# A change to a kernel

A Trainium2 kernel in raw Bass. Each change is traced through the code before it is run; then its result is given, and at the end why.

## The inputs

From the reference program:

~~~python
D_MODEL = 1024
BATCH = 1
SEQ = 256
DEPTH = 1
GRID_W = 64
CTX_LEN = 256
M_HEADS = 8
M_QK_DIM = 64
M_V_DIM = 128
M_QK = M_HEADS * M_QK_DIM
M_V = M_HEADS * M_V_DIM
M_CHUNK = 64
H_HEADS = 8
H_K_DIM = 128
H_V_DIM = 128
H_K = H_HEADS * H_K_DIM
H_V = H_HEADS * H_V_DIM
H_CHUNK = 16
FFN_HIDDEN = 2816
N_MOD = 9
EPS = 1e-6
PROJ_SIZES = (M_QK, M_QK, M_V, M_V, 2 * M_HEADS, 2 * M_HEADS,
              H_K, 2 * H_K, H_V, H_V, D_MODEL, D_MODEL)
DEPTH_2 = 2
D_FF = 2816
NSA_HEADS = 8
NSA_GROUPS = 2
NSA_HPG = NSA_HEADS // NSA_GROUPS
NSA_DH = 64
CMP_BLOCK = 32
CMP_STRIDE = 16
CMP_HIDDEN = 256
SEL_BLOCK = 64
SEL_TOPN = 16
WINDOW = 512
Q_BLOCK = 64
GLA_HEADS = 4
GLA_DK = 128
GLA_DV = 256
GLA_RANK = 16
GLA_TAU = 16.0
GLA_CHUNK = 64
REL_BUCKETS = 32
REL_MAX_DIST = 1024
NEG = -1e30
D_IN = sum(W_IN_SPLITS)
_drawn_inputs = setup_inputs
def setup_inputs(seed=0):
    out = dict(first_inputs(seed))
    for name, value in second_inputs(seed + 1).items():
        if name != "x":
            out[name + "_2"] = value
    return out
def setup_inputs(seed=0):
    import zlib
    import numpy as np
    out = dict(_drawn_inputs(seed))
    spreads = {}
    factors = {'mlstm_norm': 4.247,
     'hgrn_lb_logits': 5.844,
     'hgrn_norm': 2.743,
     'cmp_pos_k_2': 4.309,
     'gla_a_b_2': 2.905,
     'ffn2_norm': 3.015}
    for name, (base, spread) in spreads.items():
        noise = np.random.default_rng([zlib.crc32(name.encode()), seed]).standard_normal(out[name].shape)
        drawn = base * np.exp(spread * noise) if base else spread * noise
        out[name] = jnp.asarray(drawn.astype(out[name].dtype))
    for name, factor in factors.items():
        out[name] = (out[name] * factor).astype(out[name].dtype)
    return out
~~~

## The kernel

This version passes the check below. Parts that the changes do not touch are left out, as marked.

~~~python
import math
import numpy as np
import concourse.bass as bass
from concourse import mybir
from contextlib import ExitStack
F32 = mybir.dt.float32
F32R = mybir.dt.float32r
I32 = mybir.dt.int32
ALU = mybir.AluOpType
ACT = mybir.ActivationFunctionType
AX = mybir.AxisListType
P = 128
D = 1024
KD = D // P
S = 256
ST = S // P
F = 2816
FT = F // P
N = 512
CW = 4
FIRST = 16512
SLOTS = 4
# ... lines 23 to 25 left out
MOD_STEPS = 18
# ... lines 27 to 29 left out
def build(nc, t, out):
    ctx = ExitStack()
    with ctx:
# ... lines 33 to 46 left out
        X = sb("X", [P, 2 * ST, D])
# ... lines 48 to 59 left out
        rstd = sb("rstd", [P, 4])
        diag = sb("diag", [P, 4, P])
# ... lines 62 to 94 left out
        both = room(4096, 2, 2, S)
# ... lines 96 to 116 left out
        part = room(4096, 4, N)
# ... lines 118 to 137 left out
        rows = xn[:, :, :].rearrange("p a b -> p (a b)")
# ... lines 139 to 229 left out
        pair = [ctx.enter_context(nc.psum_tensor(f"pair{i}", [P, 2, N], F32)) for i in range(4)]
        bank = [pair[i // 2][:, i % 2, :] for i in range(8)]
# ... lines 232 to 276 left out
        resid = sem("residual_updated")
# ... lines 278 to 288 left out
        rstd_done = sem("rstd_on_diagonal")
        x_turned = sem("normalized_turned")
        x_whole = sem("normalized_whole")
        x_split = sem("normalized_split")
# ... lines 293 to 371 left out
        NCH = t["stream"].shape[0]
# ... lines 373 to 398 left out
        QUAD = KD
# ... lines 400 to 425 left out
        def _(sp):
            for j in range(SLOTS):
                sp.dma_start(ring[:, j], t["stream"][j]).then_inc(loaded[j], 16)
            turns, whole = NCH // SLOTS, (QUAD + MOD_STEPS + 2) // SLOTS + 1
# ... lines 430 to 445 left out
        def _(pe):
            c = Count()
            owed = []
            def mm(o, l, r, start, stop, inc=None):
                m = pe.matmul(o, l, r, start=start, stop=stop)
                if inc is not None:
                    m.then_inc(inc, 1)
                elif owed:
                    m.then_inc(owed.pop(), 1)
# ... lines 455 to 461 left out
            def mm3(o, lh, ll, wl, wh, start, stop, inc=None):
                mm(o, lh, wl, start, False)
                mm(o, ll, wh, False, False)
                mm(o, lh, wh, False, stop, inc)
            def group_tile(n, ch, first, last, lhs, width, rows=P, i=None, cper=0, nper=0):
                bank_wait(n, i, nper)
                for k in range(KD):
                    if first and k % CW == 0:
# ... lines 470 to 473 left out
                    elif last and k == CW - 1:
                        inc = read[ch % SLOTS]
                    mm(acc[n % 4][0:rows, 0:width], lhs(k), ring[:, (ch + k // CW) % SLOTS, k % CW, 0:width],
                       k == 0, k == KD - 1, inc)
                if last:
                    owed.append(read[(ch + 1) % SLOTS])
            def quad_part(q, k, w, inc=None):
                groups = 2 * len(MODS[q])
                for g in range(groups):
                    mm(bank[4 + q % 2][32 * g:32 * g + 32, :], scT[:, k, :], w[:, g, :], k == 0, k == KD - 1,
                       inc if g == groups - 1 else None)
            def quad_sum(q):
# ... lines 486 to 490 left out
                for r, i, v in sums:
                    for j in range(2):
                        g = 2 * i + j
                        mm(bank[4 + q % 2][32 * g:32 * g + 32, :], unit[:, 32 * r:32 * r + 32], v[:, j, :], r == 0,
# ... lines 495 to 504 left out
            def modulation():
                pe.wait_ge(consts, FIRST_CONSTS)
                pe.wait_ge(sc_done, 1)
                for k in range(KD):
                    if k == KD - 2:
                        norm_wide(range(0, 2))
                    chunk_wait(c.chunk)
                    quad_part(0, k, ring[:, c.chunk % SLOTS], mod_full if k == KD - 1 else None)
                    owed.append(read[c.chunk % SLOTS])
# ... lines 514 to 520 left out
            def norm_wide(slices=range(KD)):
                for k in slices:
                    if k == 6 and slices.start:
                        pe.wait_ge(mod_kept, 1)
                    for t_ in range(4):
                        if k == 0:
                            pe.wait_ge(rstd_done, c.rstd + t_ + 1)
                        m = pe.matmul(bank[k][:, t_ * P:(t_ + 1) * P], X[:, t_, k * P:(k + 1) * P],
                                      diag[:, t_, :], start=True, stop=True)
                        if owed and t_ == 0:
                            m.then_inc(owed.pop(), 1)
                    m.then_inc(x_turned, 1)
# ... lines 533 to 538 stand in the diff
                        if h == 0:
                            pe.wait_ge(rstd_done, c.rstd + t_ + 1)
                        for j in range(4):
                            k = 4 * h + j
                            m = pe.matmul(norm_bank(t_, h)[:, j * P:(j + 1) * P], X[:, t_, k * P:(k + 1) * P],
                                          diag[:, t_, :], start=True, stop=True)
                            if owed and j == 0:
                                m.then_inc(owed.pop(), 1)
                        m.then_inc(x_turned, 1)
                c.rstd += 2
                c.split += 4
            def turn_raw(kind, q, at):
                h, t_ = divmod(q, 2)
                if kind == "down":
                    pe.wait_ge(resid, at + q + 1)
                else:
                    pe.wait_ge(evac[(at + q) % 4], (at + q) // 4 + 1)
                for j in range(4):
                    k = 4 * h + j
                    m = pe.transpose(raw_bank(kind, q)[:, j * P:(j + 1) * P], X[:, t_, k * P:(k + 1) * P], ident[:, :])
                    if owed and j == 0:
                        m.then_inc(owed.pop(), 1)
                m.then_inc(x_turned, 1)
            def ffn(nt, raw=None, raw_next=False, double=False, bias=False):
                block_chunk.append(c.chunk)
                T = nt * P
                if raw is None:
# ... lines 566 to 570 left out
                def root_row():
                    for t_ in range(2):
                        pe.wait_ge(rstd_done, c.rstd + t_ + 1)
                        mm(bank[5][:, t_ * P:(t_ + 1) * P], ones[:, 0:P], diag[:, t_, :], True, True,
                           root_full if t_ else None)
                    c.rstd += 2
                def raw_start():
                    c.split += 4
                    c.raw += 1
                    for part in range(2):
                        for f in range(2):
                            if f == 0:
                                pe.wait_ge(x_split, c.split - 2 + 2 * part)
                            if part == 0 and f:
# ... lines 585 to 587 left out
                            up_steps(f, f, [(half, range(CW * part, CW * part + CW)) for half in range(2)])
                            if part:
                                owed.append(read[(c.chunk + f) % SLOTS])
                                if f == int(double):
                                    root_row()
                            elif f == 0:
                                turn_raw(raw[0], 3, raw[1])
                def up_tile(j, f):
# ... lines 596 to 601 left out
                    elif f == 0:
                        steps = [(half, range(k, k + CW)) for k in (0, CW) for half in range(2)]
                    elif f == SUMMED_WITHIN and nt == 4:
# ... lines 605 to 608 left out
                    owed.append(read[(c.chunk + j) % SLOTS])
                def up_steps(j, f, steps):
                    for half, ks in steps:
                        if f == 0 and half == 0 and raw is None:
                            pe.wait_ge(x_split, c.split - (KD - max(ks.stop, 2) if nt == 4 else 2 - ks.start // 2))
                        o = pair[f % 2][:, half, :]
                        for k in ks:
                            wl, wh = weights(j, 2 * k + half, P)
# ... lines 617 to 629 left out
                def down_tile(j, i):
                    low_wait(j)
                    fs = (2 * i, 2 * i + 1)
# ... lines 633 to 637 left out
                    pe.wait_ge(gl4_done if nt == 4 else g_done, c.f + fs[last_chunk] + 1)
                    passes = [(f, t_, n) for f in fs for n in range(2) for t_ in range(nt)] if not last_chunk else \
                             [(f, t_, n) for n in range(2) for t_ in range(nt) for f in fs]
                    for f, t_, n in passes:
# ... lines 642 to 644 left out
                        if nt == 4 and f == 0 and n == 1 and t_ == 0:
                            pe.wait_ge(prod4_done, c.f + FT)
                        wl, wh = weights(j, 2 * (f % 2) + n, N)
# ... lines 648 to 668 left out
                c.resid += 2 * nt
                if nt == 2:
                    c.f += FT
                c.block += 1
            def down(nt, kt, src):
                for n in range(2):
                    for k in range(kt):
# ... lines 676 to 679 left out
                        for t_ in range(nt):
# ... lines 681 to 685 left out
                            elif q % CW == CW - 1 and t_ == nt - 1:
# ... lines 687 to 689 left out
                            if k == kt - 1 and q % CW == CW - 1 and t_ == nt - 1:
                                owed.append(read[ch % SLOTS])
# ... lines 692 to 696 left out
            def dense_tokens(groups, tiles, src, width=N):
                for g in range(groups):
                    for n, t_ in enumerate(tiles):
# ... lines 700 to 709 left out
            def dense_features(lo, hi, jobs=(0, 1, 2, 3), rows=P):
                for m, j in enumerate(jobs):
                    bank_wait(c.acc)
                    last = m == len(jobs) - 1
                    for k in range(KD):
# ... lines 715 to 717 left out
                        mm(acc[c.acc % 4][0:rows, 0:hi - lo],
                           ring[:, (c.chunk + k // CW) % SLOTS, k % CW, j * P:j * P + rows], xT[:, k, lo:hi],
                           k == 0, k == KD - 1, inc)
                    c.acc += 1
                owed.append(read[(c.chunk + 1) % SLOTS])
                c.chunk += 2
            def flips(src, u, ready=None, value=None):
                if ready is not None:
# ... lines 726 to 734 left out
            def mlstm():
                both = (xT_r, xTl_r)
                mix_chunk.append(c.chunk)
                c.mix = 0
                def gates():
                    pe.wait_ge(wg_split, 2)
                    for k in range(KD):
# ... lines 742 to 748 stand in the diff
                side_pair(both, last=False)
                pre_settled((7,))
                pe.wait_ge(rows_c, 2)
                for n in range(4):
                    mm(misc[1][:, n * 40:(n + 1) * 40], gr[:, n * P:(n + 1) * P], ident[0:40, 0:40], True, True)
                pe.wait_ge(em_done, 1)
# ... lines 755 to 757 left out
                def scores(h):
                    if h:
                        pe.wait_ge(p_done, 2 * h)
                    for n in range(4):
                        for i in range(2):
                            b = bank[score_banks[i][n // 2]]
# ... lines 764 to 784 left out
                for s in range(H):
# ... lines 786 to 789 left out
                    side_pair(both, (2, 3) if s in (0, 2) else (0, 1), last=s != 1, early=first_values if s == 1 else None)
                values(H - 1)
                side_pair(both, between=lambda: flips(Hm, 0, hm_half, 1))
# ... lines 793 to 799 left out
            def quad(src, between, raw_next=False):
                turned = c.tr + 2
                for part_ in range(2):
                    for i in range(4):
                        g, t_ = divmod(i, 2)
                        n, ts_ = c.acc + i, slice(t_ * P, (t_ + 1) * P)
                        if (part_, i) in between:
                            between[part_, i]()
                        if part_ == 0:
                            bank_wait(n)
                        if i == 0:
                            pe.wait_ge(tr_out, turned - 2 + 2 * part_)
                        for k in range(CW):
                            wl, wh = mix_weights(CW * (2 * part_ + g) + k, slice(0, N), t_ == 0)
                            k_, last = CW * part_ + k, part_ == 1 and k == CW - 1
                            whole = src[0][part_] if type(src[0]) is list else src[0]
                            mm3(acc[n % 4], whole[:, k_, ts_], src[1][:, k_, ts_], wl, wh, k_ == 0, last,
                                acc_full if last else None)
                        if t_:
                            owed.append(read[(c.chunk + 2 * part_ + g) % SLOTS])
# ... lines 820 to 824 left out
            def feature_part(part_, jobs, span):
                for j in jobs:
# ... lines 827 to 830 left out
                    for k in range(CW * part_, CW * part_ + CW):
                        wl, wh = mix_weights(k, slice(j * P, (j + 1) * P), j == jobs[0])
# ... lines 833 to 835 left out
            def token_part(part_, tiles):
                for t_ in tiles:
# ... lines 838 to 840 left out
                    for k in range(CW * part_, CW * part_ + CW):
                        wl, wh = mix_weights(k, slice(0, N), t_ == tiles[0])
# ... lines 843 to 922 left out
            def hgrn():
                pe.wait_ge(permuted, 1)
                def beside(hg, l):
# ... lines 926 to 929 left out
                    elif hg == 0:
# ... lines 931 to 936 left out
                for hg in range(2):
# ... lines 938 to 944 left out
                    for l in range(LEVELS):
                        for d in range(2):
                            level(hg, l, d)
                        beside(hg, l)
# ... lines 949 to 955 left out
            def bias_toeplitz():
                pe.wait_ge(bias_dma, 32)
                pe.matmul(bank[7][0:H, 0:RW], table, onehot, start=True, stop=True).then_inc(bias_rows, 1)
# ... lines 959 to 962 left out
            def mix_weights(k, cols, wait, apart=1):
                m, slot = c.mix + k // CW * apart, (c.chunk + k // CW * apart) % SLOTS
                if wait and k % 2 == 0:
                    pe.wait_ge(mix_low_ready, 2 * split_before(len(mix_chunk) - 2, m) + k % CW // 2 + 1)
                at = slice(k % CW * N + cols.start, k % CW * N + cols.stop)
                return ring_r[:, slot].rearrange("p a b -> p (a b)")[:, at], mix_high(len(mix_chunk) - 2, m)[:, at]
            def group_done():
                owed.append(read[(c.chunk + 1) % SLOTS])
                c.chunk += 2
                c.mix += 2
            def pre_bank():
                if c.pre >= 8:
                    pe.wait_ge(pre_out[c.pre % 8], c.pre // 8)
                c.pre += 1
                return bank[pre_of(c.pre - 1)]
            def pre_settled(banks):
                for n in range(c.pre - 8, c.pre):
# ... lines 980 to 993 stand in the diff
                            mm(b[0:rows, 0:span], wh, rest[:, k, 0:span], False, False)
                            mm(b[0:rows, 0:span], wh, whole[:, k, 0:span], False, k == KD - 1,
                               pre_full if k == KD - 1 else None)
                        if first and part == 0 and b is fs[0][0]:
                            first()
                    for b, ts_ in ts:
                        for k in range(CW * part, CW * part + CW):
                            wl, wh = mix_weights(k, slice(0, width), True)
                            mm3(b[:, 0:width], whole[:, k, ts_], rest[:, k, ts_], wl, wh, k == 0, k == KD - 1,
                                pre_full if k == KD - 1 else None)
                    if part == 0:
                        owed.append(read[c.chunk % SLOTS])
                        if between:
                            pe.wait_ge(x_split, turned)
                            between()
                        if beside is not None:
                            index = c.pre
                            cmp_bank = pre_bank()
                            compress(beside, 0, cmp_bank)
                if beside is None:
                    group_done()
                    return None
                owed.append(read[(c.chunk + 2) % SLOTS])
                compress(beside, 1, cmp_bank)
                owed.append(read[(c.chunk + 3) % SLOTS])
                c.chunk += 4
                c.mix += 4
                return index
            def side_pair(src, tiles=(0, 1), last=True, between=None, early=None):
                for part in range(2):
                    for n, t_ in enumerate(tiles):
                        if between and part and n:
                            between()
                        if early and not part and n:
                            early()
                        b = side[(c.side + n) % 2]
                        if part == 0 and c.side + n >= 2:
                            pe.wait_ge(side_out[(c.side + n) % 2], (c.side + n) // 2)
                        ts_ = slice(t_ * P, (t_ + 1) * P)
                        for k in range(CW * part, CW * part + CW):
                            wl, wh = mix_weights(k, slice(0, N), n == 0)
# ... lines 1035 to 1037 left out
                            elif last and n and k == CW - 1:
                                inc = read[c.chunk % SLOTS]
                            mm3(b, src[0][:, k, ts_], src[1][:, k, ts_], wl, wh, k == 0, k == KD - 1, inc)
# ... lines 1041 to 1043 left out
            def compress(x, part, b):
                ch = c.chunk + 1 + 2 * part
                chunk_wait(ch)
                for l in range(8 * part, 8 * part + 8):
# ... lines 1048 to 1107 left out
            def attention():
# ... lines 1109 to 1136 left out
                def values(j):
# ... lines 1138 to 1148 left out
                    for kind in range(2):
                        for g, f in enumerate(halves):
# ... lines 1151 to 1170 left out
            def mix_root_row():
                for t_ in range(2):
                    pe.wait_ge(rstd_done, c.rstd + t_ + 1)
                    mm(bank[5][:, t_ * P:(t_ + 1) * P], ones[:, 0:P], diag[:, t_, :], True, True,
                       mix_root_full if t_ else None)
                c.rstd += 2
            def layer():
                ffn(2, raw=("down", c.resid - 4), raw_next=True, double=not c.layer)
                mix_chunk.append(c.chunk)
                c.mix = 0
                c.split += 4
                c.layer += 1
                at = c.resid - 4
                pre_group(range(4), turned=c.split, between=mix_root_row, first=lambda: turn_raw("down", 3, at))
# ... lines 1185 to 1187 left out
                first = pre_group(range(4), beside=0)
                second = pre_group(range(4), beside=1)
                compress_sum(0, first)
                pre_group(range(4))
                key_out()
                compress_sum(1, second)
                pre_group((0,), (0, 1), 16, 280, 280)
# ... lines 1195 to 1203 left out
                for n in range(4):
# ... lines 1205 to 1210 left out
                    for k in range(CW):
                        wl, wh = mix_weights(CW * g + k, slice(0, N), t_ == 0)
                        mm3(b, oaT_high[:, k, ts_], oaT_low(k)[:, ts_], wl, wh, k == 0, k == CW - 1,
                            side_full if k == CW - 1 else None)
                    c.side += 1
                    if t_:
                        owed.append(read[(c.chunk + g) % SLOTS])
# ... lines 1218 to 1222 left out
                side_pair((hT_high, hT_low), between=lambda: flips(y2, 0, y_done, c.y - 2))
                def sums_settled():
                    for n in (c.side - 2, c.side - 1):
                        pe.wait_ge(side_out[n % 2], n // 2 + 1)
                assert c.acc % 4 == 0
                quad((yT_halves, yT_low), {(0, 2): sums_settled, (0, 3): lambda: flips(y2, 1, y_done, c.y)}, True)
                ffn(2, raw=("quad", c.acc - 4), raw_next=c.layer == 1)
# ... lines 1230 to 1236 stand in the diff
            norm()
            ffn(2, raw_next=True, bias=True)
            layer()
            layer()
        @block.scalar
        def _(act):
# ... lines 1243 to 1249 left out
            act.dma_start(X[:, 0:2, :], t["x"]).then_inc(inputs, 16)
            act.dma_start(X[:, 2:4, :], t["ctx"]).then_inc(inputs, 16)
# ... lines 1252 to 1272 left out
            def norm(nt, source, a_of=None, b_of=None, ahead=None, midway=None, by_tile=False):
                for q in range(2 * nt):
                    t_, n = divmod(q, nt) if by_tile else divmod(q, nt)[::-1]
                    if q == nt and midway:
                        midway()
                    if source == "residual":
                        act.wait_ge(resid, c.resid - 2 * nt + q + 1)
                    elif source == "products":
                        m = c.acc - 4 + q
                        act.wait_ge(evac[m % 4], m // 4 + 1)
                    c.squares += 1
                    if q >= 4:
                        act.wait_ge(squares, c.squares - 4)
                    act.activation(junk[:, q % 4, :], X[:, t_, n * N:(n + 1) * N], ACT.Square, scale=D ** -0.5,
                                   accum_out=ss[:, n, t_:t_ + 1]).then_inc(squares, 1)
                    if n:
                        c.sd += 1
                        act.wait_ge(var_done, c.sd)
                        act.wait_ge(squares, c.squares)
                        act.activation(sd[:, t_:t_ + 1], ss[:, 1, t_:t_ + 1], ACT.Sqrt,
                                       bias=var[:, t_:t_ + 1]).then_inc(sd_done, 1)
                if a_of is None:
                    return
                if ahead:
                    ahead()
                for k in range(KD if nt == 4 else 0):
                    c.turned += 1
                    act.wait_ge(x_turned, c.turned)
                    for half in range(2):
                        a, b = a_of(2 * half), b_of(2 * half)
                        cols = slice(half * S, (half + 1) * S)
                        ins = act.activation(xTl[:, k, cols], bank[k][:, cols], ACT.Identity, bias=b[:, k:k + 1],
                                             scale=a[:, k:k + 1])
                    ins.then_inc(x_whole, 1)
                for q in range(4 if nt == 2 else 0):
                    h, t_ = divmod(q, 2)
                    c.turned += 1
                    act.wait_ge(x_turned, c.turned)
                    a, b = a_of(t_), b_of(t_)
                    for j in range(4):
                        k = 4 * h + j
                        ins = act.activation(xT[:, k, S + t_ * P:S + (t_ + 1) * P],
                                             norm_bank(t_, h)[:, j * P:(j + 1) * P], ACT.Identity,
                                             bias=0.0 if b is None else b[:, k:k + 1], scale=a[:, k:k + 1])
                    ins.then_inc(x_whole, 1)
            def norm_raw(kind, gain, double=False, beside=None):
                def out_of(q):
                    h, t_ = divmod(q, 2)
                    c.turned += 1
                    act.wait_ge(x_turned, c.turned)
# ... lines 1323 to 1327 left out
                    ins.then_inc(x_whole, 1)
# ... lines 1329 to 1338 left out
                for q in range(4):
                    n, t_ = divmod(q, 2)
                    if kind == "down":
                        act.wait_ge(resid, c.resid - 4 + q + 1)
# ... lines 1343 to 1373 left out
            def split(b, j):
# ... lines 1375 to 1378 left out
            def mix_split(l, m):
                ch = mix_chunk[l + 1] + m
                act.wait_ge(loaded[ch % SLOTS], 16 * (ch // SLOTS + 1))
                if l < 0 and m >= 3:
                    if m in (24, 25):
                        act.wait_ge(permuted, 1)
                    before = mix_chunk[0] + (m - 3 if m < 24 else 19 if m < 26 else m - 2 if m < 46 else max(43, m - 4))
                    act.wait_ge(read[before % SLOTS], before // SLOTS + 1)
                for half in (slice(0, 2 * N), slice(2 * N, 4 * N)):
                    act.activation(mix_high(l, m)[:, half], ring[:, ch % SLOTS].rearrange("p a b -> p (a b)")[:, half],
                                   ACT.Copy).then_inc(mix_high_ready, 1)
# ... lines 1390 to 1395 left out
            def ffn(nt, then_ffn=False, then_mix=None, raw=False, double=False):
                def root_take():
                    c.raw += 1
                    act.wait_ge(root_full, c.raw)
                    act.activation(rootB, bank[5][:, 0:S], ACT.Copy).then_inc(root_out, 1)
                def hidden_high(f):
                    act.wait_ge(prod4_done, f + 1)
                    if 2 <= f < FT - 1:
# ... lines 1404 to 1415 left out
                def gate(f):
# ... lines 1417 to 1423 left out
                    act.activation(sil2[:, f % 2, :], both[:, f % 2, 0, :], ACT.Silu).then_inc(sil_done, 1)
                def ahead(j):
                    if j + 3 < BLOCK:
                        split(c.block, j + 3)
                    elif then_ffn and j + 3 < BLOCK + 2:
                        split(c.block + 1, j + 3 - BLOCK)
                    elif then_mix is not None and j + 3 < BLOCK + 2:
                        mix_split(then_mix, j + 3 - BLOCK)
                if not double:
                    split(c.block, 2)
                for j, (what, i) in enumerate(ffn_order(nt)):
                    if nt == 4 and what == "up":
                        gate_wide(i)
                        ahead(j)
                        beside_up(i)
                        if i == FT - 2:
                            hidden_high(0)
                            hidden_high(1)
                        if i == FT - 1:
                            sqrt_table()
                    elif nt == 4:
                        if 2 * i + 2 < FT:
                            hidden_high(2 * i + 2)
# ... lines 1447 to 1452 stand in the diff
                            root_take()
                        gate(i)
                        ahead(j)
                        if i == FT - 1:
                            sqrt_table()
                    else:
                        ahead(j)
                if nt == 2:
                    c.f += FT
                c.block += 1
                c.resid += 2 * nt
            def first_modulated():
                split(0, 0)
                act.wait_ge(mod_done, 2)
            def first_ahead():
                act.dma_start(wg, t["wg"]).then_inc(wg_in, 16)
            def mlstm():
# ... lines 1470 to 1480 left out
                for j in range(4):
                    act.wait_ge(pre_full, c.pre + 1)
                    act.activation(km[:, j, :], bank[pre_of(c.pre)][:, :], ACT.Identity,
# ... lines 1484 to 1692 left out
            def attention():
# ... lines 1694 to 1700 left out
                def turned(j, g):
# ... lines 1702 to 1742 left out
                def beside(s):
# ... lines 1744 to 1765 left out
                for j in range(PAIRS):
                    for g in range(2):
                        exps(j, g)
                    beside(2 * j)
                    for g in range(2):
                        turned(j, g)
                    beside(2 * j + 1)
                    output(j)
                c.ns += PAIRS
            def layer(l):
# ... lines 1776 to 1786 left out
                act.activation(rootM, bank[5][:, 0:S], ACT.Copy).then_inc(mix_root_out, 1)
# ... lines 1788 to 1800 left out
                for t_ in range(2):
                    pre_take((vsw[:, t_, :], lambda b: b[:, 0:S], ACT.Identity, rstd[:, t_:t_ + 1]),
# ... lines 1803 to 1836 left out
                split(c.block, 0)
                norm_raw("quad", gains2[:, 3 * l + 2, :], beside=lambda: split(c.block, 1))
                ffn(2, l == 0, raw=True)
            modulation()
            act.wait_ge(inputs, 32)
            norm(4, "inputs", lambda t_: normA[:, t_ // 2, :], lambda t_: modT[:, 0:8, t_ // 2],
                 first_modulated)
# ... lines 1844 to 1850 stand in the diff
            ffn(2, True)
            layer(0)
            layer(1)
            norm(2, "residual")
            for t_ in range(2):
                for n in range(2):
                    cols = slice(n * N, (n + 1) * N)
# ... lines 1858 to 1860 left out
        def _(dve):
# ... lines 1862 to 1866 left out
            def quad_row(q):
# ... lines 1868 to 1872 left out
                ins = dve.tensor_tensor(out=modrow[0:rows_, q % 2, :], in0=bank[4 + q % 2][0:rows_, :],
# ... lines 1874 to 1925 left out
            def beside_up(f):
# ... lines 1927 to 1939 left out
                if f == FT - 1:
                    dve.wait_ge(gate_in, 16 * 4)
            def first_vars(nt):
                dve.wait_ge(squares, c.squares + nt)
                dve.tensor_scalar(var[:, 0:nt], ss[:, 0, 0:nt], EPS, None, ALU.add).then_inc(var_done, nt)
            def rstds(nt):
                c.squares += 2 * nt
                for t_ in range(nt):
                    c.sd += 1
# ... lines 1949 to 1958 stand in the diff
                    if nt == 4:
                        high_, whole, low_ = xT_r[:, q, :], xTl[:, q, :], xTl_r[:, q, :]
                    else:
                        h, t_ = divmod(q, 2)
                        ks, at = slice(4 * h, 4 * h + 4), S + t_ * P
                        high_, whole, low_ = xT_r[:, ks, at - S:at - S + P], xT[:, ks, at:at + P], xT_r[:, ks, at:at + P]
                    dve.wait_ge(x_whole, c.turned + q + 1)
                    step(dve.tensor_copy(high_, whole))
                    dve.tensor_tensor(out=low_, in0=whole, in1=high_, op=ALU.subtract).then_inc(x_split, 1)
                c.turned += KD if nt == 4 else 4
            def raw_boundary(update, double=False, mix=None):
                def split_raw(q):
                    h, t_ = divmod(q, 2)
                    ks, at = slice(4 * h, 4 * h + 4), S + t_ * P
                    high_, whole, low_ = xT_r[:, ks, at - S:at - S + P], xT[:, ks, at:at + P], xT_r[:, ks, at:at + P]
                    c.turned += 1
                    dve.wait_ge(x_whole, c.turned)
                    step(dve.tensor_copy(high_, whole))
                    dve.tensor_tensor(out=low_, in0=whole, in1=high_, op=ALU.subtract).then_inc(x_split, 1)
                def low_part(n):
                    if mix is not None:
# ... lines 1980 to 1988 left out
                def roots(of):
                    for t_ in range(2):
                        r = rstd[:, of + t_:of + t_ + 1]
                        if mix is None:
# ... lines 1993 to 1995 left out
                        dve.tensor_scalar(diag[:, t_, :], ident[:, :], r, None, ALU.mult).then_inc(rstd_done, 1)
# ... lines 1997 to 2006 left out
                def gained_rows(t_):
                    dve.tensor_tensor(out=xn[:, t_, :], in0=X[:, t_, :], in1=gateB[:, 1, :],
# ... lines 2009 to 2014 left out
                step(dve.reciprocal(rstd[:, 0:2], sd[:, 0:2]))
# ... lines 2016 to 2021 left out
                if double:
# ... lines 2023 to 2025 left out
                    for t_ in range(2):
                        v, r = var[:, 2 + t_:3 + t_], rstd[:, t_:t_ + 1]
# ... lines 2028 to 2032 left out
                    step(dve.reciprocal(rstd[:, 2:4], sd[:, 2:4]))
                    step(dve.tensor_tensor(out=rstd[:, 2:4], in0=rstd[:, 2:4], in1=rstd[:, 0:2], op=ALU.mult))
# ... lines 2035 to 2041 left out
            def mix_low(l, m, halves=(0, 1)):
                slot = (mix_chunk[l + 1] + m) % SLOTS
                for n in halves:
                    half = slice(2 * n * N, 2 * (n + 1) * N)
                    dve.wait_ge(mix_high_ready, 2 * split_before(l, m) + n + 1)
                    w = ring[:, slot].rearrange("p a b -> p (a b)")[:, half]
                    dve.tensor_tensor(out=ring_r[:, slot].rearrange("p a b -> p (a b)")[:, half], in0=w,
                                      in1=mix_high(l, m)[:, half], op=ALU.subtract).then_inc(mix_low_ready, 1)
# ... lines 2050 to 2057 left out
            def ffn(nt, update, then_ffn=False, then_mix=None, raw=False, double=False, bias=False, double_next=False):
# ... lines 2059 to 2062 left out
                def ahead(j):
                    if j + 3 < BLOCK:
                        low(c.block, j + 3)
                    elif then_ffn and j + 3 == BLOCK:
                        low(c.block + 1, 0)
                    elif then_mix is not None and j + 3 == BLOCK:
# ... lines 2069 to 2077 left out
                def both_sum(f):
                    dve.wait_ge(cross_done, c.f + f + 1)
                    dve.tensor_tensor(out=both[:, f % 2, :, :], in0=pair[f % 2][:, :, 0:S], in1=cross[:, f % 2, :, :],
                                      op=ALU.add).then_inc(both_done, 1)
                    if raw:
# ... lines 2083 to 2086 left out
                        gate_ = both[:, f % 2, 0, :]
                        dve.tensor_tensor(out=gate_, in0=gate_, in1=rootB, op=ALU.mult).then_inc(gate_scaled, 1)
                def product(f):
                    dve.wait_ge(sil_done, c.f + f + 1)
                    fstep(dve.tensor_tensor(out=gf[:, f % 2, :], in0=sil2[:, f % 2, :], in1=both[:, f % 2, 1, :],
# ... lines 2092 to 2098 left out
                for j, (what, i) in enumerate(ffn_order(nt)):
                    if nt == 4 and what == "up":
                        product_wide(i)
                        ahead(j)
                        beside_up(i)
                        if i == FT - 2:
                            hidden_low(0)
                            hidden_low(1)
                    elif nt == 4:
                        if 2 * i + 2 < FT:
                            hidden_low(2 * i + 2)
# ... lines 2110 to 2115 stand in the diff
                        ahead(j)
                        if bias and i == 0:
                            dve.tensor_tensor(out=gains2[:, 0, :], in0=gains2[:, 0, :], in1=gains2[:, 6, :],
                                              op=ALU.mult).then_inc(gains_ready, 1)
                        if bias and i == 1:
                            bias_toeplitz()
                        if double and i in (6, 8):
                            t_ = i // 2 - 3
                            dve.tensor_scalar(X[:, t_, :], xn[:, t_, :], rstd[:, t_:t_ + 1], None, ALU.mult)
                    else:
                        ahead(j)
                c.block += 1
                if nt == 2:
                    c.f += FT
                    c.dn += FT - 1
                if then_ffn or then_mix is not None:
                    def finish(t_, n):
                        c.full += 1
                        dve.wait_ge(dn_full, c.full)
# ... lines 2135 to 2140 stand in the diff
                            first_vars(nt)
# ... lines 2142 to 2147 stand in the diff
                    c.turn = 1 - c.turn
                    part = tmp[:, c.turn, :]
                    ins = dve.tensor_tensor(out=part, in0=src, in1=gateB[:, slot_of(t_), cols], op=ALU.mult)
                    if out_of is None:
                        step(ins)
                    else:
                        ins.then_inc(evac[out_of % 4], 1)
                        dve.wait_ge(evac[out_of % 4], out_of // 4 + 1)
                    dve.tensor_tensor(out=X[:, t_, cols], in0=X[:, t_, cols], in1=part,
                                      op=ALU.add).then_inc(resid, 1)
# ... lines 2158 to 2162 left out
            def mlstm():
# ... lines 2164 to 2172 left out
                dve.tensor_scalar(igr, bank[4][0:40, :], bF[0:40, 32:33], None, ALU.add)
                step(dve.tensor_scalar(zr, bank[4][64:104, :], bF[64:104, 32:33], None, ALU.add))
# ... lines 2175 to 2181 left out
                def scan(dst, src, one, op0, op1, first):
                    for lo, cx, lt, end in ((0, CTX, LAT, 2 * S - 1), (32, BCTX, BLAT, S)):
                        r = slice(lo, lo + 8)
                        x0, x1 = (src[r, cx], src[r, lt]) if one is None else (one[r, 0:S], one[r, 0:S])
                        step(dve.tensor_tensor_scan(dst[r, cx], x0, src[r, cx], first, op0, op1))
# ... lines 2187 to 2208 left out
                def weights(h):
                    dve.wait_ge(s_full, h // 2 + 1)
                    lat, cx = (bank[n][:, :].rearrange("p (a b) -> p a b", b=S) for n in score_banks[h % 2])
# ... lines 2212 to 2319 left out
            def hgrn():
# ... lines 2321 to 2333 left out
                def collect(hg, l, d):
                    dve.wait_ge(lv_p[1 - d], 7 * hg + l + d)
                    dve.copy_predicated(Pd, masks[:, 2 * l + d, :].unsqueeze(1).to_broadcast([P, 8, 64]),
                                        bank[4 + d][:, :].rearrange("p (a b) -> p a b", b=64)).then_inc(lv_p[d], 1)
                def diagonal(hg):
# ... lines 2339 to 2341 left out
                    dve.tensor_copy(Pd, bank[6][:, :].rearrange("p (a b) -> p a b", b=64)).then_inc(dg_out, 1)
# ... lines 2343 to 2351 left out
                def beside(hg, l):
# ... lines 2353 to 2476 left out
            def bias_toeplitz():
                dve.wait_ge(bias_rows, 1)
                dve.tensor_copy(bias_row, bank[7][0:H, 0:RW]).then_inc(bias_out, 1)
            def rooted(t_, n, src, _):
                cols = slice(n * N, (n + 1) * N)
                dve.scalar_tensor_tensor(out=X[:, t_, cols], in0=src, scalar=half_root[:, t_:t_ + 1], in1=X[:, t_, cols],
                                         op0=ALU.mult, op1=ALU.add).then_inc(resid, 1)
# ... lines 2484 to 2490 left out
            def pre_give(fn):
                dve.wait_ge(pre_full, c.pre + 1)
                fn(bank[pre_of(c.pre)]).then_inc(pre_out[c.pre % 8], 1)
# ... lines 2494 to 2500 left out
            def attention(l):
# ... lines 2502 to 2533 left out
                def turned(j, g):
# ... lines 2535 to 2589 left out
                def beside(s):
# ... lines 2591 to 2631 left out
            def layer(l):
# ... lines 2633 to 2731 left out
                def merged(n):
                    g, t_ = divmod(n, 2)
                    part = merge[:, n, :]
                    cols = slice(g * N, (g + 1) * N)
                    dve.wait_ge(gm1_sig, l + 1)
                    side_give(lambda b: dve.tensor_tensor(out=part, in0=b[:, :], in1=r2[:, t_, cols], op=ALU.mult))
                    m = c.side - 1
                    dve.wait_ge(side_out[m % 2], m // 2 + 1)
                    dve.tensor_tensor(out=y2[:, t_, cols], in0=y2[:, t_, cols], in1=part,
# ... lines 2741 to 2754 left out
                raw_boundary(lambda t_, n: evacuate(X[:, t_, n * N:(n + 1) * N], lambda o, b: dve.tensor_tensor(
                    out=o, in0=b[:, :], in1=o, op=ALU.add)))
                ffn(2, rooted, l == 0, raw=True)
            def block_norm(dst, gain, done):
                for t_ in rstds(2):
                    for n in range(2):
                        cols = slice(n * N, (n + 1) * N)
                        dve.scalar_tensor_tensor(out=dst[:, t_, cols], in0=X[:, t_, cols], scalar=rstd[:, t_:t_ + 1],
                                                 in1=gain[:, cols], op0=ALU.mult, op1=ALU.mult).then_inc(done, 1)
            modulation()
            first_vars(4)
# ... lines 2766 to 2772 stand in the diff
            merge_second()
            residual(gated(lambda t_: 1))
            norm(2)
            ffn(2, gated(lambda t_: 2), True, bias=True, double_next=True)
            layer(0)
            layer(1)
# ... lines 2779 to 2781 left out
        def _(gp):
# ... lines 2783 to 2826 left out
            gp.wait_ge(resid, 12)
# ... lines 2828 to 2881 left out
        for part in range(2):
# ... lines 2883 to 2944 left out
    for n, at in enumerate((I0, I0 + 8, F0, F0 + 8)):
# ... lines 2946 to 2992 left out
~~~

## The check

Each version is built for the chip and then run in the instruction-level simulator with its race detector on. The run must end, and the outputs must be finite and agree with the reference within bounds. A version can fail by a data race, a semaphore race, a deadlock, NaN or inf, wrong values, a read of memory that it has not written, or a refusal by the build. The simulator fills memory that was never written with NaN and refuses most reads of bytes that still belong to an earlier tile. The race detector takes semaphore waits and drains, with what follows from them, as order. Queue order serves between TensorE's matmuls and transposes, except in the row-tile case below; on another engine it does not order a compute instruction's write after an earlier compute instruction's read, whatever the distance. It also counts as data races, when nothing orders them, two engines on one PSUM bank and 32-partition quadrant, reads included; two matmuls from different row tiles of one tiling mode into one bank and quadrant; and two Pool instructions in which different Q7 cores both read or both write the same 16 partitions, the cores being counted from each operand's start partition. A wait on an engine's compute instruction covers its earlier compute instructions. Most reads of SBUF or PSUM bytes last written under another tensor's name are refused, padding included.

## Change 1, to the kernel above

~~~diff
--- before.py
+++ after.py
@@ -533,6 +533,23 @@
                 if slices.start == 0:
                     c.rstd += 4
                     c.split += KD
+            def norm_wide_by_tile():
+                first = c.resid - 3
+                for t_, slices in enumerate((((0, 4), (0, 5), (0, 6), (0, 7), (0, 0), (0, 1)),
+                                             ((0, 2),) + tuple((1, k) for k in (4, 5, 6, 7, 0, 1, 2)),
+                                             ((0, 3), (1, 3)) + tuple((2, k) for k in range(KD)),
+                                             tuple((3, k) for k in range(KD)))):
+                    pe.wait_ge(rstd_done, c.rstd + t_ + 1)
+                    pe.wait_ge(resid, first + min(t_ + 1, 3))
+                    for u, k in slices:
+                        m = pe.matmul(bank[k][:, u * P:(u + 1) * P], X[:, u, k * P:(k + 1) * P], diag[:, u, :],
+                                      start=True, stop=True)
+                        if t_ == 3:
+                            m.then_inc(x_turned, 1)
+                        elif owed:
+                            m.then_inc(owed.pop(), 1)
+                c.rstd += 4
+                c.split += KD
             def norm():
                 for h in range(2):
                     for t_ in range(2):
@@ -742,7 +759,7 @@
                         mm(bank[4], wg_low[:, k, :], xT_r[:, k, :], k == 0, False)
                         mm(bank[4], wg_high[:, k, :], xTl_r[:, k, :], False, False)
                         mm(bank[4], wg_high[:, k, :], xT_r[:, k, :], False, k == KD - 1, gates_full if k == KD - 1 else None)
-                pre_group(range(4), x=both, span=2 * S, turned=c.split, between=gates)
+                pre_group(range(4), x=both, span=2 * S, turned=c.split, between=gates, by_slice=True)
                 pe.wait_ge(rows_a, 1)
                 pre_group(range(4), x=both)
                 pre_settled((2, 3))
@@ -980,14 +997,23 @@
                     if pre_of(n) in banks:
                         pe.wait_ge(pre_out[n % 8], n // 8 + 1)
             def pre_group(features, tokens=(), rows=P, cols=None, width=N, x=None, span=S, turned=None, between=None,
-                          first=None, beside=None):
+                          first=None, beside=None, by_slice=False):
                 whole, rest = x or x_parts
                 fs = [(pre_bank(), j * P if cols is None else cols) for j in features]
                 ts = [(pre_bank(), slice(t_ * P, (t_ + 1) * P)) for t_ in tokens]
                 for part in range(2):
-                    if turned is not None:
+                    if turned is not None and (part or not by_slice):
                         pe.wait_ge(x_split, turned - (0 if part else 2 if span == S else CW))
-                    for b, at in fs:
+                    for k in range(CW if by_slice and part == 0 else 0):
+                        pe.wait_ge(x_split, turned - KD + k + 1)
+                        for n, (b, at) in enumerate(fs):
+                            if k == 0:
+                                pe.wait_ge(x_whole, turned - KD + n + 1)
+                            wl, wh = mix_weights(k, slice(at, at + rows), True)
+                            mm(b[0:rows, 0:span], wl, whole[:, k, 0:span], k == 0, False)
+                            mm(b[0:rows, 0:span], wh, rest[:, k, 0:span], False, False)
+                            mm(b[0:rows, 0:span], wh, whole[:, k, 0:span], False, False)
+                    for b, at in fs if part or not by_slice else ():
                         for k in range(CW * part, CW * part + CW):
                             wl, wh = mix_weights(k, slice(at, at + rows), True, 1 if beside is None else 2)
                             mm(b[0:rows, 0:span], wl, whole[:, k, 0:span], k == 0, False)
@@ -1230,7 +1256,7 @@
             modulation()
             norm_wide(range(2, 8))
             ffn(4)
-            norm_wide()
+            norm_wide_by_tile()
             mlstm()
             hgrn()
             c.resid += 4
@@ -1447,6 +1473,8 @@
                         ahead(j)
                         if 2 * i + 3 < FT:
                             hidden_high(2 * i + 3)
+                        if i == FT // 2 - 1:
+                            mix_split(-1, 0)
                     elif what == "up":
                         cross_copy(i)
                         if raw and i == 0:
@@ -1844,7 +1872,7 @@
             split(0, 1)
             ffn(4)
             norm(4, "residual", lambda t_: normA[:, 2 + t_ // 2, :], lambda t_: modT[:, 16:24, t_ // 2],
-                 first_ahead, lambda: mix_split(-1, 0))
+                 first_ahead)
             mlstm()
             hgrn()
             norm(2, "residual", lambda t_: normA[:, 4, :], lambda t_: modT[:, 32:40, 0])
@@ -1949,10 +1977,14 @@
                     dve.wait_ge(sd_done, c.sd)
                     step(dve.reciprocal(rstd[:, t_:t_ + 1], sd[:, t_:t_ + 1]))
                     yield t_
-            def norm(nt, ahead=None):
+            def diagonals(nt):
                 for t_ in rstds(nt):
                     dve.tensor_scalar(diag[:, t_, :], ident[:, :], rstd[:, t_:t_ + 1], None,
                                       ALU.mult).then_inc(rstd_done, 1)
+                    yield t_
+            def norm(nt, ahead=None, rooted_before=False):
+                for t_ in () if rooted_before else diagonals(nt):
+                    pass
                 if ahead:
                     ahead()
                 for q in range(KD if nt == 4 else 4):
@@ -2110,6 +2142,8 @@
                         ahead(j)
                         if 2 * i + 3 < FT:
                             hidden_low(2 * i + 3)
+                        if i == FT // 2 - 1:
+                            mix_low(-1, 0)
                     elif what == "up":
                         both_sum(i)
                         product(i)
@@ -2135,6 +2169,7 @@
                         update(t_, n, down_bank(nt, t_, n), None)
                     raw_boundary(finish, double_next, then_mix)
                     return
+                rooted_tile = diagonals(nt)
                 for n in range(2):
                     for t_ in range(nt):
                         if (n, t_) == (1, 1):
@@ -2142,6 +2177,10 @@
                         c.full = c.full + 1
                         dve.wait_ge(dn_full, c.full)
                         update(t_, n, down_bank(nt, t_, n), None)
+                        if nt == 4 and n and t_:
+                            next(rooted_tile)
+                if nt == 4:
+                    next(rooted_tile)
             def gated(slot_of):
                 def update(t_, n, src, out_of):
                     cols = slice(n * N, (n + 1) * N)
@@ -2766,7 +2805,7 @@
             norm(4, modulation_ready)
             low(0, 1)
             ffn(4, gated(lambda t_: 0 if t_ < 2 else 3))
-            norm(4, lambda: mix_low(-1, 0))
+            norm(4, rooted_before=True)
             step(dve.memset(ones[:, :], 1.0))
             mlstm()
             hgrn()
~~~

### Trace

1. Hunks in order.
 - PE gains `norm_wide_by_tile`: all eight banks, X, `diag`; waits on `rstd_done` and `resid`, increments `x_turned`.
 - `mlstm` passes `by_slice=True` to its first `pre_group`.
 - `pre_group` gets a slice-major part 0 with waits on `x_split` and `x_whole`.
 - PE calls the new norm after `ffn(4)`.
 - ACT moves `mix_split(-1, 0)` from midway in the norm to the last wide down tile.
 - ACT's norm loses its midway argument.
 - DVE splits `diagonals` out of `norm`.
 - DVE moves `mix_low(-1, 0)` to the last down tile.
 - DVE creates `rooted_tile` and advances it between the residual updates.
 - DVE calls `norm(4, rooted_before=True)`.

2. Coverage of the new PE norm. For t_=0: tile 0 in banks 4,5,6,7,0,1. For t_=1: tile 0 in bank 2, tile 1 in 4,5,6,7,0,1,2. For t_=2: tiles 0 and 1 in bank 3, tile 2 in all eight. For t_=3: tile 3 in all eight. This gives 6+8+10+8 = 32 products, each (u, k) once. All have `start=True, stop=True` and disjoint columns. By the Trainium skill's PSUM page, `first_mm` clears bits and not data, so later columns leave earlier ones whole.

3. Does X arrive complete? DVE updates n=0 for tiles 0 to 3 (`resid` 1..4), then n=1 (5..8). PE's `c.resid` is 8 after `ffn(4)`, so `first` is 5 and the waits are 6, 7, 8, 8. Tiles 0 to 3 are complete at 5, 6, 7, 8. Each read therefore follows its write.

4. Are the banks free? At `resid` 6 the freed down banks are the four of n=0 plus (1,0) and (1,1). The first trip uses banks 4 to 7, 0 and 1; bank 2 comes at 7 and bank 3 at 8. That fits n=0 in 4..7 and n=1 in 0..3. `down_bank` is left out, so the mapping itself cannot be confirmed; nothing printed contradicts it.

5. `diag` waits: `c.rstd` is 4 after the first wide norm, so the waits are 5..8, one per tile. DVE advances at n=1 with t_=1,2,3 and once after the loop: four advances, four `rstd_done` increments. The final advance stops at the fourth yield, whose increment is already issued. `rstds` has nothing after its yield, so no counter is lost.

6. Can the DVE/ACT handshake lock? At (1,1) `first_vars(4)` waits for four new squares, which need only `resid` 4. The update then gives `resid` 6. The first advance waits for `sd_done` of tile 0. ACT needs square (n=1, tile 0), so `resid` 5, and `var_done`, already issued. The advance after (1,2) needs `resid` 6 and the one after (1,3) needs 7. The last needs 8, already reached. `c.squares += 2 * nt` runs at the first advance, after `first_vars` used the old value. The chain moves.

7. `x_turned`: the old code raised it once per k with four tiles in the bank. The new code raises it on the t_=3 product of each k, in order 0..7. The skill says matmuls complete in program order, so each increment covers the earlier tiles in its bank. ACT then reads bank k while PE writes later banks. The owed `read` increments are popped in the t_=0 group, which has six places. The wait before it depends on DVE and ACT finishing the down products, not on a ring reload beyond chunk 0 of the mixer.

8. Moved split: with FT=22, `i == FT // 2 - 1` is i=10, the last down tile. ACT waits for `loaded` of the mixer's chunk 0 (call it ch), whose slot frees when chunk ch-4 is read. PE frees that during chunk ch-3, whose split and low part were issued before. DVE's `mix_low` then waits for two `mix_high_ready` values, both from that split. PE's last down tile needs `gl4_done` for f 20 and 21, produced at i=9. No cycle forms.

9. Does the earlier split overwrite a high weight buffer still in use? The old place came after `resid` 4. The new one has no `read` wait for m=0; `loaded` proves only that chunk ch-4 was read. If `mix_high(-1, 0)` shares memory with chunk ch-3's high part, its reads must have finished. ACT passed `hidden_high(20)` at i=9, and that has extra left-out lines for `2 <= f < FT - 1`. For l>=0, `mix_split` at `j + 3 == BLOCK` likewise relies on `loaded` alone. The definition of `mix_high` and these lines are left out, so this stays the open risk without a printed failure.

10. `mix_low` in place: it writes the ring slot just loaded. PE reads that slot only after `mix_low_ready`. The order of the low and high counts starts at `split_before(-1, 0)` as before. This closes.

11. `pre_group` by slice: `turned` is 16, so k=0..3 wait for `x_split` 9..12. DVE raises these in slice order, after both high and low are written. The old wait was 12 up front. Part 1 still waits for 16. `gates` keeps its own wait at `turned`, before `bank[4]` is written.

12. Banks there: for k=0 feature n waits `x_whole` 9+n, the ACT read of bank n. The old wait, `x_split` 12, freed only banks 0..3 against ACT's reads, so the first four pre banks must lie there. If `pre_of(n)` is n, each write follows the read. The table is left out; even a permutation would be suspect only within these four. ACT's reads of other banks are not collisions.

13. Accumulation: each of the four banks gets `start=True` once, at k=0 with `wl`; then two matmuls with False, then three per slice. Part 1 continues with k=4..7 and raises `pre_full` at k=7. Interleaving groups in different banks clears nothing across them. The product set is unchanged, hence the values too. `ts` is empty and `first` is None, so nothing is skipped.

14. Removed pieces: DVE's norm now skips only the diagonals already made, and its `x_whole` waits remain. For nt=2 the unused generator issues nothing. `diag` and `rstd` entries are rewritten only slightly earlier than before, long after the first norm's matmuls, which lie before the whole FFN.

15. Weighing: counters, coverage and waits agree throughout. The riskiest access is the earlier write into `mix_high(-1, 0)`, whose buffer is unseen; next is PE's first write into freed down banks, closed by `resid` 6, 7, 8. No failure follows from the printed lines, so a pass is forecast, with a data race as the alternative.

Verdict before the run: it passes the check (chance of passing: 70 in 100).

### Result

The version passed the check. It also gave the right result on a Trainium2 chip.

## Why change 1 passed

A near version deadlocked:

~~~text
DeadlockException: Deadlock detected!
simulate(): machine quiescent with 11 timeline(s) still parked — deadlock:
  The program has branches, so an instruction said to be still to come may never run.
  Core 0: DVE is stuck at I-20761 (Reciprocal, kernel.py:1978): sd_done (Sem161) is 26 and must be >= 27. Everything found on this core that adds to it has run; ACT I-16490 (Activation, kernel.py:1318) is the last in program order.
  Core 0: SP is stuck at I-20880 (EventSemaphore, just after kernel.py:444): barrier_Pool_Activation_PE_DVE_SP_release (Sem97) is 0 and must be >= 1. PL I-20883 (EventSemaphore) would add 4, but comes 3 instructions after I-20872, where PL is stuck.
[cut]
~~~

From that version to this one:

~~~diff
--- before.py
+++ after.py
@@ -2178,7 +2178,8 @@
                         dve.wait_ge(dn_full, c.full)
                         update(t_, n, down_bank(nt, t_, n), None)
-                        if n and t_:
+                        if nt == 4 and n and t_:
                             next(rooted_tile)
-                next(rooted_tile)
+                if nt == 4:
+                    next(rooted_tile)
             def gated(slot_of):
                 def update(t_, n, src, out_of):
~~~

The easiest place to break was the early advance of `rooted_tile` in the DVE `ffn` tail. A new PE wait on `rstd_done` and four `next` calls must match four `sd_done` increments. For `nt == 4` they do: `next` runs after (1,1), (1,2), (1,3) and once after the loop. `norm(4, rooted_before=True)` then makes no second set.

The guard `if nt == 4` keeps this right for the other width. The tail loop is also reached by the last `ffn(2, rooted, l == 0, raw=True)`, where l is 1. There the near version advanced `diagonals(2)` twice, at (1,1) and after the loop. ACT's final `norm(2, "residual")` gives two `sd_done` increments, and those two advances took both.

`block_norm` then calls `rstds(2)` afresh, and `c.sd` asks for one more. The message shows this: DVE stuck at the Reciprocal I-20761, `sd_done` 26, needing 27, with every increment found on the core already run. That `block_norm` is the caller is likely; the message names the Reciprocal and its line, 1978, which is in `rstds`, but not the caller, and the call of `block_norm` is not printed.

With the guard, the nt=2 generator is created and never started, so `c.sd`, `c.squares` and `rstd_done` stay untouched. The deciding rule, that each `sd_done` increment serves one count of `c.sd`, comes from the code.

The trace in hindsight. The forecast was right. Steps 5, 6 and 14 decided it: four advances against four counts, a handshake that moves, and "For nt=2 the unused generator issues nothing". Step 14 gave one line to the guard that the near run shows to be essential and did not follow what `block_norm` would meet without it. Steps 4, 9 and 12 rested on left-out lines: `down_bank`, `mix_high` and `pre_of`. The pass settles the doubt of step 9 for the simulator's detector, and the right result on the chip is one observation beside it. The bank tables of steps 4 and 12 remain unprinted, but no conflict was reported.

To carry over. When a shared tail starts a counting generator early for one caller, list every width and caller that reaches the tail. For each, check that the counts it consumes are not claimed again by a later fresh generator.
